# A change to a kernel

A Trainium2 kernel in raw Bass. Each change is traced through the code before it is run; then its result is given, and at the end why.

## The inputs

From the reference program:

~~~python
D_MODEL = 1024
BATCH = 1
SEQ = 512
DEPTH = 1
MIX_A = D_MODEL // 2
MIX_B = D_MODEL - MIX_A
CHUNK = 128
A_GROUPS = 4
A_GROUP_DIM = MIX_A // A_GROUPS
B_HEAD_DIM = 64
B_HEADS = MIX_B // B_HEAD_DIM
LORA_W = 64
LORA_A = 64
LORA_G = 160
RWKV_COLS = 3 * MIX_B + LORA_W + LORA_A + LORA_G
IN_COLS = 2 * MIX_A + RWKV_COLS
FFN_HIDDEN = ((8 * D_MODEL + 3 * 256 - 1) // (3 * 256)) * 256
ALPHA = (2 * DEPTH) ** 0.25
BETA = (8 * DEPTH) ** -0.25
LN_EPS = 1e-5
GN_EPS = 64e-5
D_MIX = D_MODEL
D_NSA = D_MIX // 2
D_CONV = D_MIX - D_NSA
HEAD_DIM = 64
N_HEADS = D_NSA // HEAD_DIM
N_KV = 2
REP = N_HEADS // N_KV
KV_W = N_KV * HEAD_DIM
N_GATES = 3 * N_HEADS
D_IN = D_NSA + 6 * KV_W + N_GATES + 3 * D_CONV
L_CMP = 32
S_CMP = 16
L_SLC = 64
N_SEL = 16
WINDOW = 512
Q_BLOCK = 128
CMP_HIDDEN = 256
CONV_W = 3
D_FF = 2816
N_BUCKETS = 32
MAX_DIST = 128
RMS_EPS = 1e-6
NEG = -1e30
FORCE_BONUS = 1e4
_drawn_inputs = setup_inputs
def setup_inputs(seed=0):
    out = dict(first_inputs(seed))
    for name, value in second_inputs(seed + 1).items():
        if name != "x":
            out[name + "_2"] = value
    return out
def setup_inputs(seed=0):
    import zlib
    import numpy as np
    out = dict(_drawn_inputs(seed))
    spreads = {}
    factors = {'b_ada': 2.867,
     'sg_ln_g': 8.0,
     'sg_ln_b': 38.459,
     'b_s': 4.264,
     'w_up': 7.739,
     'a0': 8.0,
     'k_k': 36.487,
     'k_a': 8.0,
     'lnx_g': 8.0,
     'lnx_b': 40.588,
     'pe_cmp_k_2': 3.769}
    for name, (base, spread) in spreads.items():
        noise = np.random.default_rng([zlib.crc32(name.encode()), seed]).standard_normal(out[name].shape)
        drawn = base * np.exp(spread * noise) if base else spread * noise
        out[name] = jnp.asarray(drawn.astype(out[name].dtype))
    for name, factor in factors.items():
        out[name] = (out[name] * factor).astype(out[name].dtype)
    return out
~~~

## The kernel

This version passes the check below. Parts that the changes do not touch are left out, as marked.

~~~python
import math
import numpy as np
import concourse.bass as bass
from concourse import mybir
F32 = mybir.dt.float32
F32R = mybir.dt.float32r
ACT = mybir.ActivationFunctionType
ALU = mybir.AluOpType
AX_X = mybir.AxisListType.X
P = 128
SEQ = 512
TT = SEQ // P
DM = 1024
KC = DM // P
# ... lines 15 to 17 left out
CH = 32
# ... lines 19 to 26 left out
N_CMP = (SEQ - L_CMP) // S_CMP + 1
CMP_HID = 256
CMP_W = 32
# ... lines 30 to 32 left out
COLS, N_COLS = {}, 0
# ... lines 34 to 41 left out
CONSTS = {"ident": (0, 128), "bd64": (128, 128), "up": (256, 128), "mask_s": (384, 128), "mask_de": (512, 64),
          "ident32": (576, 32), "ident64": (608, 64), "onehot": (672, SEQ)}
N_CONST = 672 + SEQ
def shape_constants():
# ... lines 46 to 48 left out
        at, n = CONSTS[name]
# ... lines 50 to 65 left out
    large = exact + (scaled * np.float32(N_BUCKETS - exact)).astype(np.int32)
    bucket = np.where(d < exact, d, np.minimum(large, N_BUCKETS - 1))
# ... lines 68 to 74 stand in the diff
    win += [(f"k{j}", ((base + MIX + 256 * j, 256),)) for j in range(2)]
    win += [(f"r{j}", ((base + 256 * j, 256),)) for j in range(2)]
    win += [(f"v{j}", ((base + 2 * MIX + 256 * j, 256),)) for j in range(2)]
    win += [(f"pv{j}", ((MIX + 256 * j, 256),)) for j in range(2)]
# ... lines 79 to 85 stand in the diff
    for n in range(FT // 2):
        units.append((f"down1_{n}", "w_ffn_out", 2 * n * P, 2, ((0, DM),)))
# ... lines 88 to 97 left out
    return units
UNITS = weight_units()
UNIT_AT = {u[0]: n for n, u in enumerate(UNITS)}
UNIT_SIZE = [u[3] * sum(w for _, w in u[4]) for u in UNITS]
# ... lines 102 to 108 stand in the diff
    def __init__(self, eng, own):
        self.eng, self.own, self.count, self.last = eng, own, {}, None
    def done(self, ins, sem=None):
        sem = self.own if sem is None else sem
        self.count[sem.name] = self.count.get(sem.name, 0) + 1
        ins.then_inc(sem, 1)
        self.last = (sem, self.count[sem.name])
    def settle(self):
        self.eng.wait_ge(*self.last)
    def step(self, ins, sem=None):
        self.done(ins, sem)
        self.settle()
class Banks:
    def __init__(self):
        self.fills = [0] * 8
        self.drains = {"dve": [0] * 8, "act": [0] * 8}
        self.of = {}
        self.turn = 0
        self.shared = range(4, 8)
    def add(self, name, bank=None, dve=0, act=0, unit=None):
        if bank is None:
            bank = self.shared[self.turn % len(self.shared)]
            self.turn += 1
        before = {e: self.drains[e][bank] for e in self.drains}
        if unit is None:
            self.fills[bank] += 1
        self.drains["dve"][bank] += dve
        self.drains["act"][bank] += act
        after = {e: self.drains[e][bank] for e in self.drains}
        self.of[name] = (bank, self.fills[bank] if unit is None else SPLIT_AT[UNIT_AT[unit]] + 1, before, after,
                         unit is not None)
def plan_banks():
    b = Banks()
    turn = [0]
    def dense(name, drains):
        pair = 2 * (turn[0] % 2)
        turn[0] += 1
        for j, drain in enumerate(drains):
            b.add((name, j), pair + j, unit=name if j == len(drains) - 1 else None, **drain)
    def dense_rows(name, last_unit, act=0):
        for t in range(TT):
            for j in range(2):
# ... lines 151 to 157 stand in the diff
        if name == "lora0":
            b.add("bias", act=1)
        for step in EARLY.get(name, ()):
            plan_prep(b, *step)
    for name in ("pv0", "pv1", "pu0", "pu1"):
# ... lines 163 to 169 stand in the diff
            for name, drains in STAGE_BANKS[stage]:
                b.add((name[0], p, *name[1:]), **drains)
# ... lines 172 to 175 left out
        elif kind == "mixer" and args[0] == 0:
            b.shared = range(6, 8)
        elif kind == "mod_rows":
# ... lines 179 to 186 stand in the diff
        elif kind == "norm" and args[1] == 6:
            b.add(("yt", args[0]), act=1)
    b.shared = range(4, 8)
# ... lines 190 to 198 left out
    for name, at, drain in (("z", 0, dict(act=1)), ("a", 0, dict(act=1)), ("kk", 6, dict(dve=1)),
                            ("bonus", 13, dict(dve=1)), ("g", 13, dict(act=1))):
# ... lines 201 to 207 left out
STAGE_BANKS = {
# ... lines 209 to 220 left out
    "g2": tuple((("g2", c), dict(dve=1)) for c in range(NCH)),
    "yl": ((("yl",), dict(act=1)),)}
STAGE_ORDER = (("ta", 0), ("ta", 1), ("s", 0), ("n", 0), ("s", 1), ("n", 1), ("mv", 0), ("q2", 0), ("mv", 1), ("q2", 1),
# ... lines 224 to 245 stand in the diff
    order = []
    for g in range(2):
        chain = [("chain", q, n) for n in STEPS for q in range(2)] if g else []
        for n, (stage, q) in enumerate(STAGE_ORDER):
            order.append(("stage", stage, 2 * g + q))
            if 2 <= n:
                order += chain[:2]
                chain = chain[2:]
            order += BESIDE[g].get((stage, q), [])
# ... lines 255 to 261 stand in the diff
        order.append(step)
        if n in (7, 9, 11, 13):
            order.append(("mod_rows", (n - 7) // 2))
# ... lines 265 to 287 left out
    br, _, i = ITEMS[item]
# ... lines 289 to 316 left out
def build(nc, src, out):
# ... lines 318 to 321 left out
    def place(name, shape, dt=F32, at=None):
        size = (4 * int(np.prod(shape[1:])) + 31) // 32 * 32
        if at is None:
            at = byte["at"]
            byte["at"] += size
        t = nc.alloc_sbuf_tensor_at(name, list(shape), dt, offset=at)
        return t, at + size
    def sem(name):
        return ctx.enter_context(nc.semaphore(name))
    raw = [place(f"raw{i}", [P, 2048])[0] for i in range(RAW)]
# ... lines 332 to 335 left out
    act_hi, _ = place("act_hi", [P, KC, SEQ], F32R)
    act_lo, _ = place("act_lo", [P, KC, SEQ], F32R)
    xres, _ = place("xres", [P, TT, DM])
    acc, _ = place("acc", [P, 2 * DM])
    pc, _ = place("params", [P, N_COLS])
    omu, _ = place("one_minus_mu", [P, N_MU])
    oka, _ = place("one_minus_ka", [P, 4])
    affine, _ = place("affine", [P, 4, KC])
    modc, _ = place("mod_columns", [P, 2 * KC])
    ident, _ = place("ident", [P, P])
    bd64, _ = place("bd64", [P, P])
# ... lines 347 to 353 stand in the diff
    arena = byte["at"]
    nxt = arena
# ... lines 356 to 365 left out
    masks = here("masks", [P, 4 * CH])
# ... lines 367 to 382 left out
    def operand_buffers(p):
        return {"ar": here(f"ar{p}", [P, 2, SEQ]), "bt": here(f"bt{p}", [P, SEQ]), "kt": here(f"kt{p}", [P, SEQ])}
    operands = [operand_buffers(p) for p in range(2)]
    work = {n: here(n, [P, SEQ]) for n in ("cs", "kk", "sq")}
# ... lines 387 to 392 stand in the diff
    up, z = place("up", [P, P], F32, pair_at + 8192)
    grow, z = place("grow", [N_HEADS, GRID], F32, z)
    assert z <= pair_at + 12288 <= pair_end
    onehot, z = place("onehot", [P, SEQ], F32, pair_at + 16384)
    relb, _ = place("relb", [P, N_HEADS], F32, z)
# ... lines 398 to 425 left out
    xn2, _ = place("xn2", [P, TT, DM], F32, nxt)
# ... lines 427 to 458 left out
    rms_t3, _ = place("rms_t3", [P, DM], F32, z)
    row4, z = place("row4", [P, DM], F32, act_at)
    rms_t2, z = place("rms_t2", [P, DM], F32, z)
    rms_t4, _ = place("rms_t4", [P, DM], F32, z)
    squares, z = place("squares", [P, 2 * TT], F32, byte["small"])
    x_sums, _ = place("x_sums", [P, TT], F32, z)
    scratch = nc.dram_tensor("bias_rows", (N_HEADS, P, GRID), F32, kind="Internal").ap()
    banks = [ctx.enter_context(nc.psum_tensor(f"bank{i}", [P, 512], F32)) for i in range(8)]
    filled = [sem(f"filled{i}") for i in range(8)]
    drained = {"dve": [sem(f"dve_drained{i}") for i in range(8)],
               "act": [sem(f"act_drained{i}") for i in range(8)]}
# ... lines 470 to 478 stand in the diff
                             "y_hi", "y_lo", "y_lo_last", "gates_ready", "var1", "root1", "xn2_ready", "affine2", "hid_hi_ready",
                             "hid_ready", "var2", "root2", "x_ready", "x_ready_last", "x_ready2", "offset_ready", "normal_ready", "ss3", "root3", "xn3_ready", "xn3_first", "grow_ready", "strip_ready", "blk_ready", "hc_ready", "low_ready",
                             "zeroed", "cmp_scaled", "exp_done", "gate_ready", "o_ready", "upper_free", "y2_hi", "y2_lo", "squares_ready",
                             "rms_ready", "rms_root", "x_rms_ready", "x_rms_root", "x_inverse", "conv1_ready", "gelu2", "prod2", "hid2_hi", "hid2_lo", "out_ready", "keys_part", "weight_ready")}
    def job(name):
        return bank_of[name]
    def bank(name):
        return banks[job(name)[0]]
    def claim(pe, name):
        b, _, before, _, _ = job(name)
        for e in ("dve", "act"):
            if before[e]:
                pe.wait_ge(drained[e][b], before[e])
    def full_sem(name):
        b, n, _, _, by_unit = job(name)
        return (unit_used if by_unit else filled[b]), n
    def await_full(eng, name):
        eng.wait_ge(*full_sem(name))
    def await_drained(eng, name, by):
        b, _, _, after, _ = job(name)
        eng.wait_ge(drained[by][b], after[by])
    def drained_at(name, by):
        b, _, _, after, _ = job(name)
        return drained[by][b], after[by]
    def drain(name, by):
        return drained[by][job(name)[0]]
    def raw_ready(eng, n):
        eng.wait_ge(raw_landed[n % RAW], 16 * (n // RAW + 1))
# ... lines 507 to 513 stand in the diff
        return slice(c * CH, (c + 1) * CH)
# ... lines 515 to 518 left out
    def const(name):
        at, n = CONSTS[name]
        return src["consts"][:, at:at + n]
# ... lines 522 to 524 left out
    mixed, _ = place("mixed", [P, DM], F32, arena)
    def second_act(act, a, convert, affine_hi, square_x, root_x, scaled_x):
        act.wait_ge(load["strip0"], 16)
        act.dma_start(strip[:], bass.AP(scratch.tensor, P - 1, [[GRID - 1, P], [P * GRID, N_HEADS], [1, SEQ]])).then_inc(load["strip"], 16)
        act.dma_start(w2k[:], src["w2k"]).then_inc(load["tabs"], 16)
        act.dma_start(w2v[:], src["w2v"]).then_inc(load["tabs"], 16)
        affine_hi("h3", "nmp")
        act.dma_start(w1[:], src["w1"][0]).then_inc(load["w1"], 16)
# ... lines 533 to 536 left out
        def compress(kv):
# ... lines 538 to 546 left out
            if kv == "k":
                for g in range(N_KV):
                    rows = slice(HD * g, HD * g + HD)
                    a.done(act.activation(kc2[rows, g, 0:N_CMP], b[rows, N_CMP * g:N_CMP * g + N_CMP], ACT.Copy),
                           drain(("compressed", kv), "act"))
            else:
                for n in range(2 * N_KV):
                    rows = slice(CMP_W * n, CMP_W * n + N_CMP)
                    a.done(act.activation(vc4[rows, n, :], b[rows, HD * n:HD * n + HD], ACT.Copy),
                           drain(("compressed", kv), "act"))
        for name in FIRST_UNITS:
# ... lines 558 to 568 left out
            elif name in ("slc", "win"):
                keys = ksl if name == "slc" else kwn
                await_full(act, (name, 0))
                for g in range(N_KV):
                    rows = slice(HD * g, HD * g + HD)
# ... lines 574 to 668 left out
        V = dve
# ... lines 670 to 941 left out
    def finish(sp):
        for t in range(TT):
            sp.wait_ge(S["out_ready"], t + 1)
            sp.dma_start(out[0, tok(t), :], xres[:, t, :]).then_inc(load["out"], 16)
        sp.wait_ge(load["out"], 16 * TT)
# ... lines 947 to 971 stand in the diff
        r, a, bt, kt = pr["ar"][:, 0, :], pr["ar"][:, 1, :], pr["bt"][:], pr["kt"][:]
        cs, kk, sq = (work[n][:] for n in ("cs", "kk", "sq"))
        def times(out, x, y, sem=None):
# ... lines 975 to 1002 left out
    def _(pool):
        o = Order(pool, pool_step)
        def split(units):
            for n in units:
                i, size = SPLIT_AT[n], UNIT_SIZE[n]
# ... lines 1008 to 1030 stand in the diff
                d = sets[p % 2]
                for h in range(2):
# ... lines 1033 to 1047 left out
        for t in range(TT - 1):
            pool.wait_ge(load["rows2"], 32)
# ... lines 1050 to 1054 left out
    def _(act):
        a = Order(act, act_step)
        at = [0]
        def convert():
            i = at[0]
            at[0] += 1
            if i == len(SPLIT_UNITS):
                return
            n = SPLIT_UNITS[i]
            raw_ready(act, n)
            if i >= SPLIT:
                act.wait_ge(unit_used, i - SPLIT + 1)
            a.done(act.activation(whi[i % SPLIT][:, :UNIT_SIZE[n]], raw[n % RAW][:, :UNIT_SIZE[n]], ACT.Copy),
# ... lines 1068 to 1073 stand in the diff
            act.wait_ge(S["offset_ready"], TT * n + t + 1)
# ... lines 1075 to 1080 stand in the diff
                    await_full(act, (stage, k))
                    a.done(act.activation(act_hi[:, k, :], bank((stage, k))[:], ACT.Copy, scale=col(part, k)),
                           drain((stage, k), "act"))
                return
            act.wait_ge(S["affine1"], part // 2 + 1)
            for k in range(KC):
                await_full(act, (stage, k))
# ... lines 1088 to 1094 stand in the diff
        act.dma_start(up[:], const("up")).then_inc(load["gmlp"], 16)
        act.dma_start(wsT[:], src["w_s_t"]).then_inc(load["gmlp"], 16)
        act.dma_start(bs[:], src["b_s"].partition_broadcast(P)).then_inc(load["gmlp"], 16)
        act.dma_start(sg_g[:], src["sg_ln_g"].partition_broadcast(P)).then_inc(load["gmlp"], 16)
        act.dma_start(sg_b[:], src["sg_ln_b"].partition_broadcast(P)).then_inc(load["gmlp"], 16)
        act.dma_start(row_a[:], src["emb_ln_g"].partition_broadcast(P)).then_inc(load["rows0"], 16)
        act.dma_start(row_b[:], src["emb_ln_b"].partition_broadcast(P)).then_inc(load["rows0"], 16)
        act.dma_start(wup[:], src["lora_up"]).then_inc(load["masks"], 16)
        act.dma_start(gup[:], src["g_up_pad"]).then_inc(load["masks"], 16)
        act.dma_start(masks[:], const("mask_s")).then_inc(load["masks"], 16)
        act.dma_start(mask_de[:], const("mask_de").rearrange("p (a b) -> p a b", a=2)).then_inc(load["masks"], 16)
        act.dma_start(ident32[:], const("ident32")).then_inc(load["masks"], 16)
        act.dma_start(ident64[:], const("ident64")).then_inc(load["masks"], 16)
        act.dma_start(bias4[:], src["b_gates"]).then_inc(load["bias"], 16)
        def unshifted(name, j, dest, mu):
            await_full(act, (name, j))
            a.done(act.activation(dest, bank((name, j))[:], ACT.Copy, scale=omu[:, mu:mu + 1]), drain((name, j), "act"))
# ... lines 1112 to 1215 left out
        def norm_act(p, part):
# ... lines 1217 to 1223 left out
            elif part == 6:
                await_full(act, ("yt", p))
                a.done(act.activation(turned_y[q][:], bank(("yt", p))[:], ACT.Identity, bias=col("lnx_b", p),
                                      scale=col("lnx_g", p)), drain(("yt", p), "act"))
        def mixer_act(n):
            if n == 0:
                act.wait_ge(S["u_ready"], 4)
                await_drained(act, ("g1", PAIRS - 1, NCH - 1), "dve")
# ... lines 1232 to 1234 left out
            elif n == 1:
                act.wait_ge(S["yb_ready"], 2)
                a.done(act.activation(act_hi[:, 4:6, :], vT[:, 0:2, :], ACT.Copy), S["y_hi"])
# ... lines 1238 to 1251 stand in the diff
            elif kind == "norm":
                norm_act(*args)
            elif kind == "mixer":
# ... lines 1255 to 1259 left out
        act.dma_start(row_a[:], src["ln1_g"].partition_broadcast(P)).then_inc(load["rows1"], 16)
        act.dma_start(row_b[:], src["ln1_b"].partition_broadcast(P)).then_inc(load["rows1"], 16)
# ... lines 1262 to 1312 left out
        for t in TILE_ORDER[0][1:]:
# ... lines 1314 to 1317 left out
            if t == 3:
                convert()
        second_act(act, a, convert, affine_hi, square_x, root_x, scaled_x)
    @block.vector
# ... lines 1322 to 1328 stand in the diff
        def tt(out, a, b, op, sem=None):
# ... lines 1330 to 1345 stand in the diff
            d.step(V.bn_aggr(mv[:, t, :], stats[:]))
        def offset(t):
            stt(mv[:, t, 0:1], mv[:, t, 0:1], -1.0, rstd[:, t:t + 1], ALU.mult, ALU.mult, sem=S["offset_ready"])
        def normalise():
            ts(rstd[:], mv[:, :, 1], LN_EPS, op0=ALU.add, sem=S["var1"])
# ... lines 1351 to 1354 left out
        def affine_row(t, g, b, sem=None):
            tt(xres[:, t, :], xres[:, t, :], g[:], ALU.mult)
            tt(xres[:, t, :], xres[:, t, :], b[:], ALU.add, sem)
        def affine_lo(stage, part, temp):
            for k in range(KC):
# ... lines 1360 to 1368 left out
                tt(act_lo[:, k, :], full, act_hi[:, k, :].bitcast(F32), ALU.subtract, sem=S["h_lo"])
        def mod_columns(sums, part, g, b, sh, sc, sem=None):
            tt(modc[:], sums, pc[:, COLS[sh]:COLS[sh] + 2 * KC], ALU.add, sem=sem)
            ts(modc[:, KC:], modc[:, KC:], 1.0, op0=ALU.add)
# ... lines 1373 to 1379 stand in the diff
        d.step(V.memset(restart[:].rearrange("p (c t) -> p c t", t=CH)[:, :, 0:1], 0.0))
# ... lines 1381 to 1397 stand in the diff
            stt(dest[:, 1:SEQ], bank((name, j))[:, 0:SEQ - 1], pc[:, COLS["mu_l"] + mu:COLS["mu_l"] + mu + 1],
                dest[:, 1:SEQ], ALU.mult, ALU.add, sem=drain((name, j), "dve"))
        def prep_dve(p, part):
            a_, cs, sq = operands[p]["ar"][:, 1, :], work["cs"][:], work["sq"][:]
            if part == 1:
# ... lines 1403 to 1406 left out
                tt(a_, cs, a_, ALU.subtract, sem=S["cs_ready"])
            elif part == 6:
                await_full(dve, ("kk", p))
                ts(sq, bank(("kk", p))[:], 1e-24, op0=ALU.max, sem=drain(("kk", p), "dve"))
# ... lines 1411 to 1416 left out
        def pv_stats():
# ... lines 1418 to 1421 left out
            ts(rstd[:], mv[:, :, 1], LN_EPS, op0=ALU.add, sem=S["pv_std"])
# ... lines 1423 to 1430 left out
                    d.step(V.tensor_copy(stats[:, 0, 0:1], stats[:, 0, 0:1]), S["shift_ready"])
# ... lines 1432 to 1456 left out
               bs[:, g, :].unsqueeze(1).to_broadcast([P, TT, P]), ALU.add, sem=drain(("sgu", g), "dve"))
# ... lines 1458 to 1461 left out
        def add(name, o, x, y):
            d.done(V.tensor_tensor(o, x, y, ALU.add), drain(name, "dve"))
# ... lines 1464 to 1518 left out
        def norm_dve(p, part):
# ... lines 1520 to 1528 left out
            elif part == 1:
                d.step(V.tensor_reduce(out=y_mean[q][:], in_=y, op=ALU.add, axis=AX_X))
                ts(y_mean[q][:], y_mean[q][:], -1.0 / HD)
                tt(y, y, spread(y_mean[q]), ALU.add, sem=S["y_centred"])
            elif part == 3:
                dve.wait_ge(S["y_sq"], p + 1)
                d.step(V.tensor_reduce(out=y_var[q][:], in_=squares_y[q][:].rearrange("p (b n) -> p b n", n=HD), op=ALU.add, axis=AX_X))
                ts(y_var[q][:], y_var[q][:], 1.0 / HD, GN_EPS, ALU.mult, ALU.add, sem=S["y_var"])
            elif part == 5:
                dve.wait_ge(S["norm_root"], p + 1)
                d.step(V.reciprocal(y_var[q][:], y_var[q][:]))
                tt(y, y, spread(y_var[q]), ALU.mult, sem=S["y_norm"])
            elif part == 7 and p >= 2:
                norm_side(d, p)
        for kind, *args in CHUNK_SCHEDULE:
# ... lines 1544 to 1547 left out
            elif kind == "prep":
                prep_dve(*args)
            elif kind == "sgu":
# ... lines 1551 to 1564 stand in the diff
                tt(act_lo[:, 4 + n, :], vT[:, n, :], act_hi[:, 4 + n, :].bitcast(F32), ALU.subtract, sem=S["y_lo_last"])
        def residual(stage, t, gate, temp):
            for j in range(2):
                h = slice(SEQ * j, SEQ * j + SEQ)
                await_full(dve, (stage, t, j))
                tt(temp[:, h], bank((stage, t, j))[:], gate[:, h], ALU.mult, sem=drain((stage, t, j), "dve"))
            stt(xres[:, t, :], xres[:, t, :], ALPHA, temp[:], ALU.mult, ALU.add)
            layer_stats(t, xres[:, t, :])
            ts(rstd[:, t:t + 1], mv[:, t, 1:2], LN_EPS, op0=ALU.add, sem=S["var1"])
# ... lines 1574 to 1576 left out
        def x_mean_square(e, t):
            dve.wait_ge(S["squares_ready"], TT * e + TILE_ORDER[e].index(t) + 1)
            ts(x_sums[:, t:t + 1], x_sums[:, t:t + 1], 1.0 / DM, RMS_EPS, ALU.mult, ALU.add, sem=S["x_rms_ready"])
        def inverse_x(e, t):
            dve.wait_ge(S["x_rms_root"], TT * e + TILE_ORDER[e].index(t) + 1)
            d.step(V.reciprocal(x_sums[:, t:t + 1], x_sums[:, t:t + 1]), S["x_inverse"] if e else None)
            if not e:
                ts(xn2[:, t, :], xres[:, t, :], x_sums[:, t:t + 1], sem=S["xn3_first"])
# ... lines 1585 to 1623 left out
    def _(pe):
# ... lines 1625 to 1680 left out
        def rows_product(stage, n, n_units, weights, parts, t, k, turned=False):
# ... lines 1682 to 1690 left out
        def dense_rows(stage, unit, n_units, parts, begun=None, ready=None, turned=False):
            for n in range(n_units):
                early = begun is not None and n < len(begun)
                weights = begun[n] if early else next_unit(f"{unit}_{n}")[0]
                order = [(t, k) for k in range(2) for t in range(TT)]
                if n == n_units - 1:
                    order = [(t, k) for t in range(TT) for k in range(2)]
                elif n == 0 or early:
                    tiles = (TT - 1,) if early else range(TT)
                    order = [(t, k) for k in range(2) for t in tiles]
                if ready is not None and n in ready:
                    pe.wait_ge(*ready[n])
                for t, k in order:
                    if n == k == 0:
                        for j in range(2):
                            claim(pe, (stage, t, j))
# ... lines 1707 to 1716 stand in the diff
            for n, t in enumerate(tiles):
                pe.wait_ge(ready[0], ready[1] + n + 1)
                for k in features:
                    mm = pe.transpose(bank((stage, k))[:, tok(t)], source[:, t, P * k:P * k + P], ident[:])
# ... lines 1721 to 1737 stand in the diff
        def prep_pe(p, part):
# ... lines 1739 to 1779 left out
        def chunk_pe(stage, p):
            s, q = sets[p % 2], p % 2
            ar, bt, kt = operands[p]["ar"], operands[p]["bt"], operands[p]["kt"]
# ... lines 1783 to 1788 left out
            def diagonal(o, l, r):
                for b in range(2 * TT):
                    for c in range(NCH):
                        x, rows = r(b, chunk_of(c)), chunk_of(c)
# ... lines 1793 to 1820 left out
            elif stage == "mv":
# ... lines 1822 to 1824 left out
                for t in range(TT):
                    for h in range(2):
                        for c in range(NCH):
                            rows, at = chunk_of(c), P * t + HD * h
# ... lines 1829 to 1856 left out
            elif stage == "fz":
# ... lines 1858 to 1860 left out
                for t in range(TT):
                    for h in range(2):
                        for c in range(NCH):
                            rows, at = chunk_of(c), 2 * P * (t % 2) + P * h
# ... lines 1865 to 1868 left out
            elif stage == "z2":
                await_drained(pe, ("f", p), "act")
                for t in range(TT):
                    if t % 2 == 0:
                        await_drained(pe, ("z1", p, t // 2), ("act", "dve")[t // 2])
                    for h in range(2):
                        for c in range(NCH):
                            rows, at = chunk_of(c), 2 * P * (t % 2) + P * h
# ... lines 1877 to 1896 left out
            elif stage == "yl":
                for t in range(TT):
                    for h in range(2):
                        at = P * t + HD * h
                        for k, r, first in ((HD, lambda rows: s["z0"][rows, t, h, HD:P], True),
                                            (HD + 2 * CH, lambda rows: s["vt"][rows, t, head_of(h)], False)):
                            for c in range(NCH):
                                rows = chunk_of(c)
# ... lines 1905 to 1919 left out
        def norm_pe(p, part):
            q = p % 2
            if part == 0:
# ... lines 1923 to 1926 left out
                for g in range(SEQ // CH):
                    t, c = g // NCH, g % NCH
                    for h in range(2):
                        before = hs[head_of(h), g - 1, q, :] if g else zero_state[head_of(h), :]
# ... lines 1931 to 1934 left out
            elif part == 6:
                claim(pe, ("yt", p))
                pe.wait_ge(S["y_norm"], p + 1)
                for t in range(TT):
                    mm = pe.transpose(bank(("yt", p))[:, tok(t)], ys[q][:, t].rearrange("p h n -> p (h n)"), ident[:])
                fill(("yt", p), mm)
# ... lines 1941 to 1950 stand in the diff
            if len(begun) == n:
# ... lines 1952 to 1957 left out
        for kind, *args in CHUNK_SCHEDULE:
# ... lines 1959 to 1962 left out
            elif kind == "prep":
# ... lines 1964 to 1975 stand in the diff
                mod_rows(*args)
# ... lines 1977 to 1986 left out
def lay_out(inputs):
# ... lines 1988 to 1994 left out
    cols = {"c": c(x["c"]), "emb_g": c(x["emb_ln_g"]), "emb_b": c(x["emb_ln_b"]), "mu_l": c(mu[lora:lora + 128]),
# ... lines 1996 to 2003 left out
        cols[n] = c(x[n])
    params = np.concatenate([cols[n] for n in COLS], 1)
    parts = []
    for _, matrix, row, tiles, ranges in UNITS:
# ... lines 2008 to 2024 left out
def kernel(**inputs):
# ... lines 2026 to 2029 left out
    src = {n[3:]: nc.dram_tensor(n, a.shape, mybir.dt.from_np(a.dtype), kind="ExternalInput").ap()
# ... lines 2031 to 2034 left out
~~~

## The check

Each version is built for the chip and then run in the instruction-level simulator with its race detector on. The run must end, and the outputs must be finite and agree with the reference within bounds. A version can fail by a data race, a semaphore race, a deadlock, NaN or inf, wrong values, a read of memory that it has not written, or a refusal by the build. The simulator fills memory that was never written with NaN and refuses most reads of bytes that still belong to an earlier tile.

## Change 1, to the kernel above

~~~diff
--- before.py
+++ after.py
@@ -68,7 +68,6 @@
     c[:N_BUCKETS, CONSTS["onehot"][0]:][:, :SEQ] = bucket[None, :] == np.arange(N_BUCKETS)[:, None]
     return c
 def weight_units():
-    units = [(f"ada0_{k}", "w_ada", k * P, 1, ((0, 2 * DM),)) for k in range(KC)]
     base = 2 * MIX
     lora = base + 3 * MIX
     win = [("lora0", ((lora, 256),)), ("lora1", ((lora + 160, 128),))]
@@ -79,7 +78,8 @@
     win += [(f"pu{j}", ((256 * j, 256),)) for j in range(2)]
     ada = [(f"ada1_{k}", "w_ada", k * P, 1, ((3 * DM, 2 * DM),)) for k in range(KC)]
     ada += [(f"ada2_{k}", "w_ada", k * P, 1, ((2 * DM, DM), (5 * DM, DM))) for k in range(KC)]
-    units += [(name, "w_in", 0, KC, ranges) for name, ranges in win] + ada
+    win = [(name, "w_in", 0, KC, ranges) for name, ranges in win]
+    units = win[:1] + [(f"ada0_{k}", "w_ada", k * P, 1, ((0, 2 * DM),)) for k in range(KC)] + win[1:] + ada
     units += [(f"out1_{n}", "w_out", 2 * n * P, 2, ((0, DM),)) for n in range(4)]
     for m in range(FT):
         units.append((f"up1_{m}", "w_ffn_in", 0, KC, ((m * P, P), (FFN + m * P, P))))
@@ -102,7 +102,6 @@
 UNIT_START = [sum(UNIT_SIZE[:n]) for n in range(len(UNITS) + 1)]
 SPLIT_UNITS = [n for n, u in enumerate(UNITS) if u[1] != "w_ada"]
 SPLIT_AT = {n: i for i, n in enumerate(SPLIT_UNITS)}
-ADA_PE = (1, 4)
 RAW, SPLIT = 3, 2
 TILE_ORDER = ((0, 1, 3, 2), (0, 1, 2, 3))
 class Order:
@@ -151,7 +150,8 @@
                 b.add((name, t, j), 2 * t + j, dve=1, act=act, unit=last_unit if (t, j) == (TT - 1, 1) else None)
     for k in range(KC - 1):
         b.add(("h1", k), k, dve=1, act=1)
-    b.add("cols0", KC - 1, dve=1)
+    b.add(("ada", 0), KC - 1, act=1)
+    b.add(("cols", 0), KC - 1, dve=1)
     b.add(("h1", KC - 1), KC - 1, dve=1, act=1)
     for name in ("lora0", "lora1", "k0", "k1", "r0", "r1", "v0", "v1"):
         dense(name, drains=[dict(dve=1, act=1)] * (1 if name == "lora1" else 2))
@@ -163,7 +163,7 @@
         dense(name, drains=[dict(act=1)] * 2)
         for step in EARLY.get(name, ()):
             plan_prep(b, *step)
-    b.shared = range(8)
+    b.shared = range(7)
     for kind, *args in CHUNK_SCHEDULE:
         if kind == "stage":
             stage, p = args
@@ -179,8 +179,12 @@
             b.add(("mod_rows", args[0]), args[0], act=1)
         elif kind == "prep":
             plan_prep(b, *args)
-        elif kind == "cols1":
-            b.add(("cols1", args[0]), dve=1)
+        elif kind == "ada" and args[0] % KC == 0:
+            b.add(("ada", args[0] // KC), 7, act=1)
+        elif kind == "rows" and args[0] == 2:
+            b.shared = range(8)
+        elif kind == "cols":
+            b.add(("cols", args[0]), dve=1)
         elif kind == "norm" and args[1] == 0:
             for h in range(2):
                 b.add(("y", args[0], h), dve=1)
@@ -224,22 +228,22 @@
                ("q4", 0), ("q4", 1), ("r2", 0), ("tb", 0), ("r2", 1), ("tb", 1), ("r3", 0), ("r3", 1), ("fz", 0),
                ("fz", 1), ("z2", 0), ("z2", 1), ("g1", 0), ("g1", 1), ("g2", 0), ("g2", 1), ("yl", 0), ("yl", 1))
 BESIDE = {
-    0: {("ta", 0): [("prep", 2, 0)], ("ta", 1): [("prep", 2, 1)], ("s", 0): [("prep", 2, 5)], ("n", 0): [("prep", 2, 2)],
-        ("n", 1): [("prep", 2, 6), ("prep", 2, 7)], ("mv", 0): [("prep", 2, 4)], ("q2", 0): [("prep", 2, 8), ("sgu", 0)],
-        ("mv", 1): [("prep", 2, 9)], ("q2", 1): [("prep", 2, 10), ("sgu", 1)], ("q4", 0): [("prep", 2, 11), ("sgu", 2)],
-        ("q4", 1): [("prep", 2, 12), ("sgu", 3)], ("r2", 0): [("prep", 3, 0)], ("tb", 0): [("ada", 1)],
-        ("r2", 1): [("prep", 3, 1), ("prep", 3, 5)], ("tb", 1): [("prep", 3, 2)], ("r3", 0): [("prep", 3, 6), ("prep", 3, 7)],
-        ("r3", 1): [("prep", 3, 4), ("prep", 3, 8)], ("fz", 0): [("prep", 3, 9), ("prep", 0, 13)],
-        ("fz", 1): [("prep", 3, 10), ("prep", 3, 11)], ("z2", 0): [("prep", 3, 12)], ("z2", 1): [("prep", 1, 13)],
-        ("g1", 0): [("ada", 2)], ("g2", 0): [("ada", 3)], ("g2", 1): [("ada", 4)], ("yl", 0): [("ada", 5)]},
-    1: {("n", 1): [("ada", 6)], ("mv", 0): [("prep", 2, 13)], ("q2", 0): [("ada", 7)], ("q2", 1): [("ada", 8)],
-        ("q4", 0): [("prep", 3, 13)], ("q4", 1): [("ada", 9)], ("r2", 0): [("cols1", 0)], ("r2", 1): [("cols1", 1), ("ada", 10)],
-        ("tb", 1): [("cols1", 2)], ("r3", 0): [("cols1", 3), ("ada", 11)]}}
+    0: {("ta", 0): [("prep", 2, 0)], ("ta", 1): [("ada", 8), ("prep", 2, 1)], ("s", 0): [("prep", 2, 5)],
+        ("n", 0): [("ada", 9), ("prep", 2, 2)], ("s", 1): [("ada", 10)],
+        ("n", 1): [("ada", 11), ("prep", 2, 6), ("prep", 2, 7)], ("mv", 0): [("prep", 2, 4)],
+        ("q2", 0): [("ada", 12), ("prep", 2, 8), ("sgu", 0)], ("mv", 1): [("prep", 2, 9)],
+        ("q2", 1): [("ada", 13), ("prep", 2, 10), ("sgu", 1)], ("q4", 0): [("ada", 14), ("prep", 2, 11), ("sgu", 2)],
+        ("q4", 1): [("ada", 15), ("rows", 1), ("prep", 2, 12), ("sgu", 3)], ("r2", 0): [("prep", 3, 0)],
+        ("r2", 1): [("cols", 1), ("prep", 3, 1), ("prep", 3, 5)], ("tb", 1): [("ada", 16), ("prep", 3, 2)],
+        ("r3", 0): [("ada", 17), ("prep", 3, 6), ("prep", 3, 7)], ("r3", 1): [("ada", 18), ("prep", 3, 4), ("prep", 3, 8)],
+        ("fz", 0): [("prep", 3, 9), ("prep", 0, 13)], ("fz", 1): [("ada", 19), ("prep", 3, 10), ("prep", 3, 11)],
+        ("z2", 0): [("ada", 20), ("prep", 3, 12)], ("z2", 1): [("prep", 1, 13), ("ada", 21)],
+        ("g1", 0): [("ada", 22)], ("g1", 1): [("ada", 23)], ("g2", 0): [("rows", 2)]},
+    1: {("mv", 0): [("prep", 2, 13)], ("q4", 0): [("prep", 3, 13)]}}
 AT_END = {("fz", 0): [("norm", 0, 0), ("norm", 1, 0)], ("fz", 1): [("norm", 0, 1), ("norm", 0, 2)],
           ("z2", 0): [("norm", 1, 1), ("norm", 1, 2), ("norm", 0, 3), ("norm", 0, 4)],
           ("z2", 1): [("norm", 1, 3), ("norm", 1, 4), ("norm", 0, 5)], ("g1", 0): [("norm", 0, 6), ("norm", 1, 5)],
-          ("g1", 1): [("norm", 1, 6), ("norm", 0, 7), ("ada", 12)], ("g2", 0): [("norm", 1, 7)], ("g2", 1): [("ada", 13)],
-          ("yl", 0): [("ada", 14)], ("yl", 1): [("ada", 15)]}
+          ("g1", 1): [("norm", 1, 6), ("norm", 0, 7)], ("g2", 0): [("norm", 1, 7)]}
 STEPS = [g for g in range(1, SEQ // CH - 1)]
 QUARTER = SEQ // 4
 def chunk_schedule():
@@ -255,7 +259,7 @@
             if g:
                 order += AT_END.get((stage, q), [])
         assert not chain
-    order += [("mixer", 0), ("ada", 16), ("mixer", 1)]
+    order += [("mixer", 0), ("mixer", 1)]
     chain = [("chain", 2 + q, n) for n in STEPS for q in range(2)]
     begun = [("out1", n, t, k) for n in range(2) for k in range(2) for t in range(TT - 1)]
     for n, step in enumerate(chain):
@@ -347,7 +351,6 @@
     stats, _ = place("stats", [P, 2, 6])
     mv, _ = place("mean_var", [P, TT, 2])
     rstd, _ = place("rstd", [P, TT])
-    ones, _ = place("ones", [P, 1])
     bias4, _ = place("bias4", [4, SEQ])
     byte["small"] = byte["at"]
     byte["at"] += 64
@@ -387,6 +390,7 @@
     pair_end = nxt
     h_temp, _ = place("h_temp", [P, 2, SEQ], F32, pair_at + 12288)
     rps = [operands[q]["ar"][:, 0, :] for q in range(2)]
+    ada_rows = [acc[:, 0:SEQ]] + [operands[q]["ar"][:, 1, :] for q in range(2)]
     squares_y, turned_y = ([operands[q][n] for q in range(2)] for n in ("kt", "bt"))
     row_a, _ = place("row_a", [P, DM], F32, pair_at)
     row_b, _ = place("row_b", [P, DM], F32, pair_at + 4096)
@@ -470,9 +474,9 @@
     raw_landed = [sem(f"raw_landed{i}") for i in range(RAW)]
     hi_ready, lo_ready, unit_used, ada_used = sem("hi_ready"), sem("lo_ready"), sem("unit_used"), sem("ada_used")
     act_step, dve_step, pool_step = sem("act_step"), sem("dve_step"), sem("pool_step")
-    load = {n: sem(f"load_{n}") for n in ("x", "params", "consts", "masks", "gmlp", "rows0", "rows1", "rows2",
+    load = {n: sem(f"load_{n}") for n in ("x0", "x1", "x2", "x3", "params", "consts", "masks", "gmlp", "rows0", "rows1", "rows2",
                                           "bias", "out", "rel", "tabs", "w1", "strip0", "strip", "rows3", "rows4")}
-    S = {n: sem(n) for n in ("silu_c", "future_ready", "ada_used_pe", "ada_scaled", "xn_ready", "affine1", "h_hi", "h_lo", "shift_ready", "lora_ready",
+    S = {n: sem(n) for n in ("silu_c", "future_ready", "xn_ready", "affine1", "h_hi", "h_lo", "shift_ready", "lora_ready",
                              "kk_raw", "kk_sq", "cs_ready", "exp_ready", "minus_ready", "r_ready", "ep_ready", "rows_free", "root_ready", "inverse_ready", "norm_root", "prep_ready",
                              "operands_ready", "u_ready", "wst_ready", "pv_ready", "pv_std", "pv_root", "gelu_ready",
                              "r0_ready", "zero_ready", "y_centred", "y_sq", "y_var", "y_norm", "yb_ready",
@@ -507,7 +511,7 @@
     def col(name, j=0):
         return pc[:, COLS[name] + j:COLS[name] + j + 1]
     def ada_unit(i):
-        return f"ada{1 + (i - 1) // KC}_{(i - 1) % KC}"
+        return UNIT_AT[f"ada{i // KC}_{i % KC}"]
     def tok(t):
         return slice(t * P, (t + 1) * P)
     def chunk_of(c):
@@ -947,25 +951,20 @@
     @block.sync
     def _(sp):
         sp.dma_start(pc[:], src["params"]).then_inc(load["params"], 16)
-        at, n = CONSTS["ident"]
-        sp.dma_start(ident[:], const("ident")).then_inc(load["consts"], 16)
-        sp.dma_start(bd64[:], const("bd64")).then_inc(load["consts"], 16)
         for n in range(len(UNITS)):
             if n >= RAW:
                 m = n - RAW
                 if m in SPLIT_AT:
                     sp.wait_ge(lo_ready, SPLIT_AT[m] + 1)
                 else:
-                    at = m - sum(1 for i in SPLIT_UNITS if i < m)
-                    by_pe = sum(1 for i in ADA_PE if i <= at)
-                    if at in ADA_PE:
-                        sp.wait_ge(S["ada_used_pe"], by_pe)
-                    else:
-                        sp.wait_ge(ada_used, at + 1 - by_pe)
-            if n == RAW:
-                sp.dma_start(xres[:], src["x"].rearrange("b (t p) d -> p (b t) d", p=P)).then_inc(load["x"], 16)
+                    sp.wait_ge(ada_used, m + 1 - sum(1 for i in SPLIT_UNITS if i < m))
             sp.dma_start(raw[n % RAW][:, :UNIT_SIZE[n]],
                          src["weights"][:, UNIT_START[n]:UNIT_START[n + 1]]).then_inc(raw_landed[n % RAW], 16)
+            if n == 0:
+                for t in range(TT):
+                    sp.dma_start(xres[:, t, :], src["x"][0, tok(t), :]).then_inc(load[f"x{t}"], 16)
+                sp.dma_start(ident[:], const("ident")).then_inc(load["consts"], 16)
+                sp.dma_start(bd64[:], const("bd64")).then_inc(load["consts"], 16)
         finish(sp)
     def prep_side(o, p, part):
         pr = operands[p]
@@ -1008,23 +1007,9 @@
                 pool.wait_ge(hi_ready, i + 1)
                 pool.tensor_tensor(wlo[i % SPLIT][:, :size], raw[n % RAW][:, :size], whi[i % SPLIT][:, :size],
                                    ALU.subtract).then_inc(lo_ready, 1)
-        def ada(i):
-            r = raw[UNIT_AT[ada_unit(i)] % RAW][:]
-            pool.wait_ge(S["ada_scaled"], i)
-            if i == 1:
-                await_full(pool, "cols0")
-            elif i == KC + 1:
-                await_full(pool, ("cols1", 3))
-            if (i - 1) % KC == 0:
-                o.done(pool.tensor_copy(acc[:], r), ada_used)
-            else:
-                o.done(pool.tensor_tensor(acc[:], acc[:], r, ALU.add), ada_used)
-            pool.wait_ge(ada_used, KC - len(ADA_PE) + i)
         split(SPLIT_UNITS[:len(W_IN1)])
         for kind, *args in CHUNK_SCHEDULE:
-            if kind == "ada":
-                ada(*args)
-            elif kind == "prep":
+            if kind == "prep":
                 prep_side(o, *args)
             elif kind == "stage" and args[0] == "s":
                 p = args[1]
@@ -1068,6 +1053,7 @@
                    hi_ready)
         act.wait_ge(load["params"], 16)
         a.done(act.activation(pc[:, COLS["c"]:COLS["c"] + KC], pc[:, COLS["c"]:COLS["c"] + KC], ACT.Silu), S["silu_c"])
+        convert()
         act.wait_ge(S["var1"], 1)
         a.done(act.activation(rstd[:], rstd[:], ACT.Sqrt), S["root1"])
         def normalise(n, t, sem):
@@ -1075,6 +1061,10 @@
             a.done(act.activation(xres[:, t, :], xres[:, t, :], ACT.Identity, bias=mv[:, t, 0:1], scale=rstd[:, t:t + 1]), sem)
         for t in range(TT):
             normalise(0, t, S["xn_ready"])
+        def ada_rows_act(n):
+            await_full(act, ("ada", n))
+            a.done(act.activation(ada_rows[n], bank(("ada", n))[:], ACT.Copy), drain(("ada", n), "act"))
+        ada_rows_act(0)
         def affine_hi(stage, part):
             if isinstance(part, str):
                 for k in range(KC):
@@ -1088,7 +1078,6 @@
                 a.done(act.activation(act_hi[:, k, :], bank((stage, k))[:], ACT.Identity,
                                       bias=affine[:, part + 1, k:k + 1], scale=affine[:, part, k:k + 1]),
                        drain((stage, k), "act"))
-        convert()
         affine_hi("h1", 0)
         act.dma_start(relb[0:N_BUCKETS, :], src["rel_bias_t"]).then_inc(load["rel"], 16)
         act.dma_start(onehot[0:N_BUCKETS, :], const("onehot")[0:N_BUCKETS]).then_inc(load["rel"], 16)
@@ -1238,14 +1227,10 @@
             else:
                 act.wait_ge(S["yb_ready"], n + 1)
                 a.done(act.activation(act_hi[:, 4 + n, :], vT[:, n, :], ACT.Copy), S["y_hi"])
-        def ada_act(i):
-            n = UNIT_AT[ada_unit(i)]
-            raw_ready(act, n)
-            a.done(act.activation(raw[n % RAW][:], raw[n % RAW][:], ACT.Copy, scale=col("c", (i - 1) % KC)), S["ada_scaled"])
         for kind, *args in CHUNK_SCHEDULE:
-            if kind == "ada":
-                ada_act(*args)
-            if kind == "stage":
+            if kind == "rows":
+                ada_rows_act(*args)
+            elif kind == "stage":
                 chunk_act(*args)
             elif kind == "prep":
                 prep_act(*args)
@@ -1322,7 +1307,6 @@
     def _(dve):
         d = Order(dve, dve_step)
         V = dve
-        counts = {"ada": 0}
         def ts(out, in0, s1, s2=None, op0=ALU.mult, op1=None, sem=None):
             d.step(V.tensor_scalar(out, in0, s1, s2, op0, op1) if op1 is not None else
                    V.tensor_scalar(out, in0, s1, None, op0), sem)
@@ -1330,16 +1314,6 @@
             d.step(V.tensor_tensor(out, a, b, op), sem)
         def stt(out, a, s, b, op0, op1, sem=None):
             d.step(V.scalar_tensor_tensor(out=out, in0=a, scalar=s, in1=b, op0=op0, op1=op1), sem)
-        def ada(i):
-            n = UNIT_AT[f"ada0_{i}"]
-            raw_ready(dve, n)
-            if i == 0:
-                dve.wait_ge(S["silu_c"], 1)
-            r, c = raw[n % RAW][:], col("c", i)
-            if i == 0:
-                ts(acc[:], r, c, sem=ada_used)
-            else:
-                stt(acc[:], r, c, acc[:], ALU.mult, ALU.add, sem=ada_used)
         def layer_stats(t, source):
             d.step(V.bn_stats(stats[:, 0, :], source[:, 0:512]))
             d.step(V.bn_stats(stats[:, 1, :], source[:, 512:1024]))
@@ -1373,7 +1347,6 @@
             tt(affine[:, part, :], pc[:, COLS[g]:COLS[g] + KC], modc[:, KC:], ALU.mult)
             tt(affine[:, part + 1, :], pc[:, COLS[b]:COLS[b] + KC], modc[:, KC:], ALU.mult)
             tt(affine[:, part + 1, :], affine[:, part + 1, :], modc[:, 0:KC], ALU.add, sem=S["affine1"])
-        d.step(V.memset(ones[:], 1.0))
         d.step(V.memset(grow[:, SEQ:], -NEG), S["future_ready"])
         d.step(V.memset(restart[:], 1.0))
         d.step(V.memset(zero_state[:], 0.0), S["zero_ready"])
@@ -1381,17 +1354,12 @@
         dve.wait_ge(load["params"], 16)
         ts(omu[:], pc[:, COLS["mu_l"]:COLS["mu_l"] + N_MU], -1.0, 1.0, ALU.mult, ALU.add)
         ts(oka[:], pc[:, COLS["k_a"]:COLS["k_a"] + 4], -1.0, 1.0, ALU.mult, ALU.add)
-        for i in (0, 2):
-            ada(i)
-        dve.wait_ge(load["x"], 16)
         for t in range(TT):
+            dve.wait_ge(load[f"x{t}"], 16)
             layer_stats(t, xres[:, t, :])
         normalise()
-        for i in range(RAW, KC):
-            if i not in ADA_PE:
-                ada(i)
-        await_full(dve, "cols0")
-        mod_columns(bank("cols0")[:, 0:2 * KC], 0, "emb_g", "emb_b", "b_sh1", "b_sc1", sem=drain("cols0", "dve"))
+        await_full(dve, ("cols", 0))
+        mod_columns(bank(("cols", 0))[:, 0:2 * KC], 0, "emb_g", "emb_b", "b_sh1", "b_sc1", sem=drain(("cols", 0), "dve"))
         affine_lo("h1", 0, h_temp)
         def shifted(name, j, dest, mu, sem=None):
             await_drained(dve, (name, j), "act")
@@ -1551,14 +1519,9 @@
                 gate_u(*args)
             elif kind == "norm":
                 norm_dve(*args)
-            elif kind == "cols1":
-                q, rows = args[0], operands[0]["ar"][:, 1, :].rearrange("p (a n) -> p a n", a=4)
-                await_full(dve, ("cols1", q))
-                tt(rows, bank(("cols1", q))[:].rearrange("p (a n) -> p a n", a=4),
-                   ident[:].unsqueeze(1).to_broadcast([P, 4, P]), ALU.mult, sem=drain(("cols1", q), "dve"))
-                d.step(V.tensor_reduce(out=modc[:, 4 * q:4 * q + 4], in_=rows, op=ALU.add, axis=AX_X))
-                if q == 3:
-                    mod_columns(modc[:], 2, "ln1_g", "ln1_b", "b_sh2", "b_sc2")
+            elif kind == "cols":
+                await_full(dve, ("cols", 1))
+                mod_columns(bank(("cols", 1))[:, 0:2 * KC], 2, "ln1_g", "ln1_b", "b_sh2", "b_sc2", sem=drain(("cols", 1), "dve"))
             elif kind == "mixer" and args[0] >= 2:
                 n = args[0]
                 dve.wait_ge(S["y_hi"], n + 1)
@@ -1707,10 +1670,21 @@
                     mm = rows_product(stage, n, n_units, weights, parts, t, k, turned)
                 if n < n_units - 1:
                     mm.then_inc(unit_used, 1)
-        def columns(name):
-            for j in range(2 * KC):
-                mm = pe.matmul(bank(name)[:, j:j + 1], acc[:, P * j:P * j + P], ones[:], start=False, stop=j == 2 * KC - 1)
-            mm.then_inc(filled[job(name)[0]], 1)
+        def ada(i):
+            n = ada_unit(i)
+            if i % KC == 0:
+                claim(pe, ("ada", i // KC))
+            raw_ready(pe, n)
+            for j in range(4):
+                mm = pe.matmul(bank(("ada", i // KC))[CH * j:CH * j + CH, :], col("c", i % KC).to_broadcast([P, CH]),
+                               raw[n % RAW][:, SEQ * j:SEQ * j + SEQ], start=i % KC == 0, stop=i % KC == KC - 1)
+            mm.then_inc(ada_used, 1)
+        def columns(n):
+            claim(pe, ("cols", n))
+            await_drained(pe, ("ada", n), "act")
+            for i in range(4):
+                mm = pe.matmul(bank(("cols", n))[:, i:2 * KC:4], ada_rows[n][:, P * i:P * i + P], ident[:, 0:P:CH], start=True, stop=True)
+            mm.then_inc(filled[job(("cols", n))[0]], 1)
         def turn_x(stage, ready, source=xres, features=range(KC), tiles=range(TT)):
             for k in features:
                 claim(pe, (stage, k))
@@ -1721,17 +1695,13 @@
                     if n == TT - 1:
                         mm.then_inc(filled[job((stage, k))[0]], 1)
         pe.wait_ge(S["silu_c"], 1)
-        claim(pe, "cols0")
-        for i in ADA_PE:
-            raw_ready(pe, i)
-            for j in range(2 * KC):
-                mm = pe.matmul(bank("cols0")[:, j:j + 1], raw[i % RAW][:, P * j:P * j + P], col("c", i),
-                               start=(i, j) == (ADA_PE[0], 0), stop=False)
-            mm.then_inc(S["ada_used_pe"], 1)
+        for i in range(5):
+            ada(i)
         pe.wait_ge(load["consts"], 32)
         turn_x("h1", (S["xn_ready"], 0), features=range(KC - 1))
-        pe.wait_ge(ada_used, KC - len(ADA_PE))
-        columns("cols0")
+        for i in range(5, KC):
+            ada(i)
+        columns(0)
         turn_x("h1", (S["xn_ready"], 0), features=range(KC - 1, KC))
         def fill(name, mm):
             mm.then_inc(filled[job(name)[0]], 1)
@@ -1941,10 +1911,10 @@
         def mod_rows(j):
             if j == 0:
                 pe.wait_ge(load["bias"], 16)
-                pe.wait_ge(ada_used, 3 * KC - len(ADA_PE))
+                await_drained(pe, ("ada", 2), "act")
             claim(pe, ("mod_rows", j))
             b = bank(("mod_rows", j))
-            pe.matmul(b[:], ones[:].to_broadcast([P, P]), acc[:, SEQ * j:SEQ * j + SEQ], start=True, stop=False)
+            pe.matmul(b[:], ident[:, CH * j:CH * j + 1].to_broadcast([P, P]), ada_rows[2], start=True, stop=False)
             fill(("mod_rows", j), pe.matmul(b[:], ident[0:4, j:j + 1].to_broadcast([4, P]), bias4[:], start=False, stop=True))
         begun = []
         def out1(n, t, k):
@@ -1964,12 +1934,10 @@
                 prep_pe(*args)
             elif kind == "norm":
                 norm_pe(*args)
-            elif kind == "cols1":
-                q = args[0]
-                pe.wait_ge(ada_used, 2 * KC - len(ADA_PE))
-                claim(pe, ("cols1", q))
-                fill(("cols1", q), pe.matmul(bank(("cols1", q))[:], ones[:].to_broadcast([P, P]),
-                                             acc[:, SEQ * q:SEQ * q + SEQ], start=True, stop=True))
+            elif kind == "ada":
+                ada(*args)
+            elif kind == "cols":
+                columns(*args)
             elif kind == "sgu":
                 spatial(*args)
             elif kind == "mod_rows":
~~~

### Trace

1. The hunks, in order.
- `weight_units`: `lora0` becomes unit 0, `ada0_0..7` units 1..8, then the rest of `win`.
- `ADA_PE` goes.
- `plan_banks`: `("ada", 0)` (act=1), `("cols", 0)` (dve=1) and `("h1", 7)` share bank 7. In the schedule `("ada", 1)` and `("ada", 2)` get bank 7, and `shared` is `range(7)` until `rows 2`.
- `BESIDE`, `AT_END` and the order list: new `ada`, `rows` and `cols` steps.
- `ones` goes; `ada_rows` aliases `acc[:, 0:SEQ]` and the two `ar[:, 1, :]`.
- Semaphores: `x` splits into `x0..x3`; `ada_used_pe` and `ada_scaled` go.
- `ada_unit` returns an index.
- sync: a new wait count and per-tile x loads after unit 0.
- gpsimd: `ada` removed.
- act: `convert()` moved up, `ada_rows_act` added, `ada_act` removed.
- vector: `ada` removed, x waits per tile, `cols` rewritten.
- tensor: `ada`, `columns` and `mod_rows` rewritten, start-up reordered.

2. Do the raw slots recycle correctly in the new unit order? With `RAW = 3`, units 0, 1, 2 go to raw0, raw1, raw2 without a wait. Unit 3 (`ada0_2`) has m = 0, which is in `SPLIT_AT` with index 0, so sync waits `lo_ready` for 1. Unit 4 has m = 1 and waits `ada_used` for 1+1-1 = 1. Unit 11 has m = 8 and waits for 9-1 = 8, which is ada number 7 finished. Unit 12 has m = 9 (`lora1`) and waits `lo_ready` for 2. Each wait names the last reader of the slot.

3. Can `lo_ready` reach 1 early enough? The pool's printed split waits `hi_ready` for i+1 = 1 on `lora0`. On act, the moved `convert()` stands right after `S["silu_c"]` and before `act.wait_ge(S["var1"], 1)`. It needs only `raw_ready(act, 0)`, that is `raw_landed[0]` at 16. Neither PE nor the vector engine is in that chain, so unit 3 can load.

4. Are the x tiles awaited? Sync issues four DMAs, each with its own `load[f"x{t}"]`, and the vector engine waits 16 on each before `layer_stats(t, ...)`. One semaphore per DMA, full count 16, is the safe form. Act reaches `xres` only after `offset_ready`, so the tiles are ordered for it too.

5. Are the new matmuls legal? `ada(i)` writes `bank[CH * j:CH * j + CH, :]`, that is partitions 0, 32, 64 and 96, 32 rows each, 512 fp32 columns, one bank. The stationary operand is a `[P, 32]` broadcast of `col("c", k)`, and the moving operand is 512 columns of raw. The Trainium skill's TensorE page allows output starts at 0/32/64/96 as column tiles. All four have `start` set at k = 0; its PSUM page clears bits per bank and written quadrant, so one j does not clear another's bits. That accumulation is sound.

6. Run PE from the start. It waits `silu_c` for 1, then `ada(0)`: `claim` on `("ada", 0)` has before = 0 for both drains, so no wait. `raw_ready` for n = 1 wants `raw_landed[1]` at 16. Four matmuls follow, then `mm.then_inc(ada_used, 1)`. Trips 1..4 do the same, leaving `ada_used` = 5. `turn_x` with features 0..6 then increments `filled[0]` to `filled[6]`, once each. Trips 5, 6 and 7 raise `ada_used` to 8.

7. What does act wait for before copying the accumulated row? After `normalise(0, t, ...)` comes `ada_rows_act(0)`, whose first line is `await_full(act, ("ada", n))`. That calls `full_sem`, which returns `(unit_used if by_unit else filled[b]), n`. The plan entry is `b.add(("ada", 0), KC - 1, act=1)`: unit is None, so `by_unit` is False and `self.fills[bank] += 1` ran. The earlier bank 7 count is 0, since `("h1", 0..6)` sit in banks 0..6, so the wait is `filled[7]` >= 1.

8. Who increments `filled[7]` for that entry? The last trip of `ada`, i = 7, has `stop` true but ends with the same single `mm.then_inc(ada_used, 1)`. It has no `fill(...)` and no `filled[...]` increment. `ada_used` is a different semaphore, and `full_sem` is not altered by the diff. Could something else reach `filled[7]` in time? On the tensor queue the next candidates are `columns(0)`, ending in `filled[job(("cols", n))[0]]`, and the `turn_x` of feature 7. Both lie later.

9. Can `columns(0)` run first and let act through? It begins with `claim(pe, ("cols", n))`. For `("cols", 0)` the before counts on bank 7 are act = 1, dve = 0, so PE waits `drained["act"][7]` >= 1. `await_drained(pe, ("ada", n), "act")` asks for the same value. That increment is attached to act's activation in `ada_rows_act(0)`, which is behind the `filled[7]` wait. So act waits for `filled[7]`, PE waits for `act_drained7`, and each increment lies behind the other's wait.

10. Does any other engine break the ring? The vector engine waits `await_full(dve, ("cols", 0))`, which is `filled[7]` >= 2, so it stalls as well. The printed PSUM fills all come from tensor instructions; pool and sync carry none. The part of the PE program ahead of the stall is printed in this diff, so the ring does not hang on a left-out line.

11. The remaining places, briefly. `("ada", 1)` and `("ada", 2)` take the same form: `ada` signals only `ada_used` while `ada_rows_act` expects a `filled[7]` step, so `rows 1` and `rows 2` repeat the mismatch. `columns` reads row 32c of `ada_rows` through `ident[:, 0:P:CH]` and writes columns i, i+4, i+8, i+12, so feature chunk 4c+i lands in column 4c+i, which is right. `mod_rows` picks row 32j with `ident[:, CH * j:CH * j + 1]`, also right. Whether `ones` is still named in a left-out line cannot be told here.

12. Weighing. No earlier race or bad read was found in the printed start-up code before the stall. The missing fill increment is certain on every schedule, since it is a count never reached in straight-line code. The forecast is that act stops at `ada_rows_act(0)` and PE at the `claim` in `columns(0)`, and the run never ends.

Verdict before the run: it deadlocks (chance of passing: 4 in 100).

### Result

The version deadlocked.

~~~text
DeadlockException: Deadlock detected!
simulate(): machine quiescent with 22 timeline(s) still parked — deadlock:
  core 0 I-219: parked on SemWait { wait: SyncWait { sync_type: semaphore, id: 128, ant_name: Some("lo_ready"), wait_mode: sem_ge_imm, wait_value: Some(2), wait_reg: None }, receive_overhead_ns: 0 }
  core 0 I-2359: parked on SemWait { wait: SyncWait { sync_type: semaphore, id: 107, ant_name: Some("filled7"), wait_mode: sem_ge_imm, wait_value: Some(2), wait_reg: None }, receive_overhead_ns: 7 }
  core 0 I-452: parked on SemWait { wait: SyncWait { sync_type: semaphore, id: 127, ant_name: Some("hi_ready"), wait_mode: sem_ge_imm, wait_value: Some(2), wait_reg: None }, receive_overhead_ns: 35 }
[cut]
~~~

## Trying a fix

Steps 7 to 9 of the trace already found this fault. The printed park on `filled7` for 2 is the count of `await_full(dve, ("cols", 0))` in step 10; the parks on `lo_ready` and `hi_ready` for 2 are the split of `lora1`, likely held up behind act. The message is cut after three of 22 timelines.

~~~diff
--- before.py
+++ after.py
@@ -130,5 +130,5 @@
             self.turn += 1
         before = {e: self.drains[e][bank] for e in self.drains}
-        if unit is None:
+        if unit is None and name[0] != "ada":
             self.fills[bank] += 1
         self.drains["dve"][bank] += dve
@@ -495,4 +495,6 @@
                 pe.wait_ge(drained[e][b], before[e])
     def full_sem(name):
+        if name[0] == "ada":
+            return ada_used, KC * (name[1] + 1)
         b, n, _, _, by_unit = job(name)
         return (unit_used if by_unit else filled[b]), n
~~~

Act now waits `ada_used` for 8, 16 and 24, which the last matmul of each group raises. The plan counts no fill for these entries, so `("cols", 0)` expects `filled[7]` at 1 and `("h1", 7)` at 2, as PE delivers. All three groups are mended, and the raw release is unchanged. The remaining risk is the reuse of `ar[:, 1, :]` by `rows 1` and `rows 2`, whose other readers stand partly in left-out lines. Chance of passing: 77 in 100.

The patched version passed the check.

The run confirms that waiting on `ada_used` removes the deadlock, and that no second fault stops the simulated run; the patched version was not run on a chip. The patch cures the fault: the reader's wait is met by the last matmul of its group. It adds no order beyond that and gives up no part of the change. The name test stands in both `add` and `full_sem`, and the two must stay together. Groups 1 and 2 are mended by the same lines, though no run tested them alone. The forecast's worry about `ar[:, 1, :]` rested on left-out lines, and no race was reported.

## Why change 1 failed

The rule comes from `full_sem`: a planned entry must yield a semaphore and count that its producer raises. Before the change the sums reached their readers through `cols0`, `cols1` and `mod_rows`, whose PE fills raised `filled`, while the waits on `acc` named `ada_used` directly. The new `("ada", n)` entries have a producer of a third kind, which the plan did not know. The printed part of the message does not show the parks of act and PE that form the ring; the code gives them, and the patch, which changes only this wait and the planned counts, bears them out. A chip would hang as well (not run): the ring is in the instruction streams, not a checker rule.

The trace in hindsight. Steps 8 and 9 decided it, and both hold. Two remarks overreach. Step 1 speaks of new steps in `AT_END` and the order list, which only lose `ada` steps. Step 10 says that the PE program ahead of the stall is printed, though lines 1625 to 1680 at its head are left out; the patched version keeps them unchanged. Step 11's second fault, the same mismatch in `("ada", 1)` and `("ada", 2)`, is gone in the patched version. That version's pass also settles step 11's doubt about `ones` in left-out lines, and, for the simulator only, step 5's column tiles.

To carry over. When a change gives a planned PSUM fill a new producer, check that the semaphore and count the plan derives for its readers are the ones that producer increments, and that no later fill of the same bank is what they silently depend on.
